# A change to a kernel

A Trainium2 kernel in raw Bass. Each change is traced through the code before it is run; then its result is given, and at the end why.

## The inputs

From the reference program:

~~~python
D_MODEL = 1024
BATCH = 1
SEQ = 256
DEPTH = 2
DEC_BATCH = 8
DEC_SEQ = 4
PAST_LEN = 2048
PAGE_SIZE = 128
N_META = 16
CONV_WIDTH = 31
D_CONV = D_MODEL
N_HEADS = D_MODEL // 64
QK_NOPE = 64
QK_ROPE = 32
V_HEAD = 64
KV_LORA = 4 * QK_NOPE
Q_LORA = D_MODEL // 2
ROPE_BASE = 10000.0
Q_BLOCK = 128
D_FF = 2816
N_EXPERTS = 8
TOP_K = 2
D_EXPERT = 7 * D_MODEL // 2
N_CONV_LAYERS = (DEPTH + 1) // 2
N_ATTN_LAYERS = DEPTH // 2
N_DENSE_LAYERS = (DEPTH + 1) // 2
N_MOE_LAYERS = DEPTH // 2
ALPHA = (2.0 * DEPTH) ** 0.25
BETA = (8.0 * DEPTH) ** -0.25
SM_SCALE = (QK_NOPE + QK_ROPE) ** -0.5
LN_EPS = 1e-5
RMS_EPS = 1e-6
kernel_name = 'conformer_mla_hybrid_decode_step'
~~~

The reference program's inputs, by name, type and shape:

~~~text
x_prompt: float32 [1, 256, 1024]
x_sample: float32 [8, 4, 1024]
state_conv: float32 [1, 8, 30, 1024]
cache_ckv: float32 [1, 160, 128, 256]
cache_krope: float32 [1, 160, 128, 32]
page_table: int32 [8, 16]
meta_tokens: float32 [16, 1024]
conv_w_in: float32 [1, 1024, 2048]
conv_b_in: float32 [1, 2048]
conv_w_dw: float32 [1, 31, 1024]
conv_b_dw: float32 [1, 1024]
conv_ln_g: float32 [1, 1024]
conv_ln_b: float32 [1, 1024]
conv_w_out: float32 [1, 1024, 1024]
mla_w_in: float32 [1, 1024, 800]
mla_g_q: float32 [1, 512]
mla_g_kv: float32 [1, 256]
mla_w_uq: float32 [1, 512, 16, 96]
mla_w_uk: float32 [1, 256, 16, 64]
mla_w_uv: float32 [1, 256, 16, 64]
mla_w_out: float32 [1, 16, 64, 1024]
ffn_w_gu: float32 [1, 1024, 5632]
ffn_w_down: float32 [1, 2816, 1024]
moe_w_router: float32 [1, 1024, 8]
moe_w_gu: float32 [1, 8, 1024, 7168]
moe_w_down: float32 [1, 8, 3584, 1024]
ln_g: float32 [2, 2, 1024]
ln_b: float32 [2, 2, 1024]
~~~

## The kernel

This version passes the check below. Parts that the changes do not touch are left out, as marked.

~~~python
from contextlib import ExitStack
import numpy as np
import concourse.bass as bass
from concourse import mybir
F32 = mybir.dt.float32
F32R = mybir.dt.float32r
I32 = mybir.dt.int32
ALU = mybir.AluOpType
ACT = mybir.ActivationFunctionType
AX = mybir.AxisListType.X
P = 128
D = 1024
DC = D // P
SEQ, N_META, DEC_B, DEC_T = 256, 16, 8, 4
T_P = SEQ + N_META
# ... lines 16 to 21 left out
HEADS, NOPE, ROPE, VH = 16, 64, 32, 64
# ... lines 23 to 26 left out
NEXP, DEXP = 8, 3584
# ... lines 28 to 34 left out
TAIL = T - TAIL0
QT = T_P - TAIL0
PE_TAPS = 15
DIAGS = 28
SLOTS = P
MAX_JOBS = 12
WIDE = 1024
STEPS = -(-DEXP // WIDE)
HALVES = [min(WIDE, DEXP - WIDE * s) // 512 for s in range(STEPS)]
JOB_UNITS = 6 * sum(HALVES)
RAW, SPLIT = 6, 3
# ... lines 46 to 52 left out
U_MOUT = U_UQ + 4
U_MOE = U_MOUT + 4
# ... lines 55 to 60 left out
    order, first = [], {}
    def add(kind, s):
        first[kind, s] = len(order)
        order.extend((kind, s, part) for part in range(2 * HALVES[s]))
# ... lines 65 to 75 left out
SILU_AFTER = {last_unit("gate", s): s for s in range(STEPS)}
HID_AFTER = {last_unit("up", s): s for s in range(STEPS)}
TURN_AFTER = {FIRST["gate", s + 1] + (1 if HALVES[s + 1] == 2 else 0): s for s in range(STEPS - 1)}
# ... lines 79 to 89 stand in the diff
        for key in pattern:
# ... lines 91 to 104 stand in the diff
    add("yy", {"y": ("down", x, d)})
    return seq
FIRST_SEQ = first_jobs_schedule()
FIRST_UNITS = [unit for unit in FIRST_SEQ if unit[0] in ("gate", "up", "down")]
assert len(FIRST_UNITS) == FIRST_JOBS * JOB_UNITS
GATES, UPS, DOWNS, TURNS = {}, {}, {}, {}
# ... lines 111 to 124 left out
SPLIT_NO = {k: i for i, k in enumerate(k for k, unit in enumerate(FIRST_UNITS) if unit[1] == "H")}
SPLIT_FIRST = len(SPLIT_NO)
# ... lines 127 to 136 stand in the diff
assert VEC_ROWS <= P
def rope_tables():
# ... lines 139 to 145 left out
def build(nc, x_prompt, x_sample, state_conv, cache_ckv, cache_krope, page_table, meta_tokens,
# ... lines 147 to 185 left out
    ones = cst("ones", [P, P])
    before = cst("before", [P, P])
# ... lines 188 to 202 left out
    gate = cv("gate", [P, 2, T])
# ... lines 204 to 207 left out
    xtok = cv("xtok", [P, 3, D])
# ... lines 209 to 279 left out
    xt = mo("xt", [P, 3, D])
# ... lines 281 to 304 left out
    jobf = mo("jobf", [P, MAX_JOBS + 2])
# ... lines 306 to 317 left out
    g_hi = me("g_hi", [P, DC, SLOTS], F32R)
    g_lo = me("g_lo", [P, DC, SLOTS], F32R)
# ... lines 320 to 322 left out
    xrow = me("xrow", [P, D])
    y_row = me("y_row", [P, D])
    gbc = me("gbc", [P, D])
# ... lines 326 to 332 stand in the diff
    lgT = sg[0:NEXP, 512:512 + T]
# ... lines 334 to 340 stand in the diff
    last_t = place("last_t", A0 + 5632, [P, 3, SLOTS])
    comb = place("comb", A0 + 7168, [P, 3 * P])
    zrow = place("zrow", A0 + 4 * ACTV + 1024, [P, D])
    y_tok = [xt[:, 0], xt[:, 1], xt[:, 2], half_p[:], sg_p[:], hh_p[:]]
    rows_in = nc.dram_tensor("rows_in", [(MAX_JOBS + 1) * SLOTS, D], F32, kind="Internal").ap()
    rows_out = nc.dram_tensor("rows_out", [(MAX_JOBS + 1) * SLOTS, D], F32, kind="Internal").ap()
    ps = ctx.enter_context(nc.psum_tensor("ps", [P, 8, 512], F32))
# ... lines 348 to 361 left out
    x_ld = sem("x_ld")
    hist_ld = sem("hist_ld")
    consts_made = sem("consts_made")
# ... lines 365 to 368 left out
    unit_used = sem("unit_used")
# ... lines 370 to 419 left out
    rt_dve = sem("rt_dve")
    rt_logits = sem("rt_logits")
    rt_act = sem("rt_act")
    rt_const = sem("rt_const")
# ... lines 424 to 426 left out
    f_gt, f_gh, f_gl, f_sm, f_sp, f_hm, f_hp, f_t, f_th, f_tl, f_ts, f_fl = [
# ... lines 428 to 432 left out
    y_st = sem("y_st")
    slots_ready = sem("slots_ready")
    rows_lo = sem("rows_lo")
    rows_sent = sem("rows_sent")
    rows_ld = sem("rows_ld")
# ... lines 438 to 493 left out
    def moe_slot_base(s):
        return 32 * len([u for u in range(U_MOE) if u % RAW == s])
# ... lines 496 to 502 stand in the diff
        if u == ROPE_U:
            o = out[:, 0:UNIT].rearrange("p (c a r b n) -> p c a r b n", c=8, a=2, r=4, b=2)
# ... lines 505 to 547 left out
    def first_raw_wait(engine, k):
        i = raw_place(k)
        if k >= SWITCH:
            engine.wait_ge(first_ready(k), moe_raw_target(k - SWITCH, 0))
        else:
            engine.wait_ge(first_ready(k), (moe_slot_base(i) if i < RAW else 0) + 16 * (k // F_RAW + 1))
    def wait_place_free(engine, k):
        q = last_in_place(k)
        engine.wait_ge(unit_used, U_MOE + (0 if q is None else q + 1))
# ... lines 557 to 564 left out
        return bass.AP(tensor=a.tensor, offset=a.offset, ap=[a.ap[0], [HIST + DEC_T, DEC_B], [1, DEC_T], [1, TAPS]])
    def tap_row(m):
        return w_dw[:, m].unsqueeze(1).unsqueeze(1).broadcast_to([P, DEC_B, DEC_T, TAPS])
    def page_of(engine, s, p):
        at = slice(s * PAGES + p, s * PAGES + p + 1) if isinstance(s, int) else bass.ds(s * PAGES + p, 1)
# ... lines 570 to 586 stand in the diff
        for b in range(2):
            sp.dma_start(hist[0:half, b], state_conv[0, 4 * b:4 * b + 4].rearrange("s t d -> (s t) d")).then_inc(hist_ld, 16)
        for u in range(2, U_GU):
            load(u)
        gu_v = f_gu.rearrange("(c p) (a j n) -> p c a j n", p=P, a=2, n=P)
        with sp.Fori(0, 3) as it:
            for r in range(6):
                u = U_GU + r
                sp.wait_ge(lo_done, it * 6 + (u - RAW + 1))
                v = slot(u, UNIT).rearrange("p (c a n) -> p c a n", c=8, a=2)
                for a in range(2):
                    sp.dma_start(v[:, :, a, :], gu_v[:, :, a, bass.ds(it * 6 + r, 1), :].rearrange("p c j n -> p c (j n)")
                                 ).then_inc(raw_ready[u % RAW], 16)
# ... lines 600 to 620 left out
        with sp.Fori(1, DEC_B // 2) as it:
            for b in range(2):
                numbers = page_numbers(it * 2 + b)
                sp.wait_ge(s_pv, it * 2 + (b - 1))
# ... lines 625 to 637 left out
            return src
        def fetch_unit(to, src, ready):
# ... lines 640 to 646 stand in the diff
            if k == 0:
                sp.wait_ge(lo_done, U_MOE)
            if k >= RAW:
                wait_place_free(sp, k)
# ... lines 651 to 657 stand in the diff
            e = sp.value_load(jobi[0:1, at], min_val=0, max_val=NEXP - 1)
            gate, down = gate_src(e), down_src(e)
            for k, (kind, s, part) in enumerate(ORDER):
                u = U_MOE + k
                if after_first and k < RAW:
                    wait_place_free(sp, len(FIRST_UNITS) + k)
                else:
                    sp.wait_ge(lo_done, j * JOB_UNITS + (SPLIT_FIRST + u - RAW + 1))
                fetch_unit(slot(u, UNIT), down(s, part) if kind == "down" else gate(kind, s, part), raw_ready[u % RAW])
# ... lines 667 to 675 stand in the diff
        sp.dma_start(y_prompt[0, P - N_META:2 * P - N_META], acc[:, 1]).then_inc(stores, 16)
        sp.wait_ge(fin_out, 3)
        sp.dma_start(y_prompt[0, 2 * P - N_META:SEQ], acc[0:QT, 2]).then_inc(stores, 16)
        sp.dma_start(y_sample.rearrange("b t d -> (b t) d"), acc[QT:TAIL, 2]).then_inc(stores, 16)
    @block.gpsimd
    def _(pool):
        nc.gpsimd.memset(ident[:], 1.0).then_inc(consts_made, 1)
        nc.gpsimd.memset(ones[:], 1.0).then_inc(consts_made, 1)
        nc.gpsimd.memset(before[:], 1.0).then_inc(consts_made, 1)
        nc.gpsimd.memset(u_p[:, :, 0:HIST], 0.0).then_inc(consts_made, 1)
        nc.gpsimd.memset(eps[:, 0:1], LN_EPS).then_inc(consts_made, 1)
        nc.gpsimd.memset(zrow[:], 0.0).then_inc(zrow_made, 1)
        nc.gpsimd.memset(eps[:, 1:2], RMS_EPS).then_inc(consts_made, 1)
        pool.wait_ge(consts_made, 6)
        nc.gpsimd.affine_select(out=ident[:], in_=ident[:], compare_op=ALU.is_equal, fill=0.0, base=0,
                                pattern=[[-1, P]], channel_multiplier=1).then_inc(consts_made, 1)
        nc.gpsimd.affine_select(out=before[:], in_=before[:], compare_op=ALU.is_gt, fill=0.0, base=0,
                                pattern=[[1, P]], channel_multiplier=-1).then_inc(consts_made, 1)
# ... lines 694 to 711 left out
        pool.wait_ge(unit_used, U_MOUT)
# ... lines 713 to 722 left out
        nc.gpsimd.memset(lt8[:], 1.0).then_inc(rt_const, 1)
        nc.gpsimd.memset(valid[:], 0.0).then_inc(rt_const, 1)
        nc.gpsimd.memset(lg[:], 0.0).then_inc(rt_const, 1)
        nc.gpsimd.iota(jobf[:], pattern=[[1, MAX_JOBS + 2]], base=0, channel_multiplier=0,
# ... lines 727 to 738 stand in the diff
        nc.gpsimd.memset(valid[0:TAIL, 2], 1.0).then_inc(rt_const, 1)
        pool.wait_ge(rt_act, 6)
        pool.wait_ge(y_st, ZERO_STORES * 16)
        pool.wait_ge(slots_ready, 1)
        for b, (t0, n) in enumerate(TB):
            for o in range(2):
                pool.indirect_dma_start(out=rows_in, out_offset=bass.IndirectOffsetOnAxis(ap=slot_i[0:n, 0, o, b:b + 1], axis=0),
# ... lines 746 to 752 stand in the diff
                       allow_small_or_imprecise_dtypes=True).then_inc(slot_made, 1)
        pool.wait_ge(f_st, 2 * FIRST_JOBS * 16)
# ... lines 755 to 761 left out
    def _(act):
        own = [0]
        def chain(ins):
            own[0] += 1
            ins.then_inc(act_own, 1)
            act.wait_ge(act_own, own[0])
        flat = [conv_b_in[0].rearrange("(r p) -> r p", p=P), ln_g.rearrange("a b (c p) -> (a b c) p", p=P),
# ... lines 769 to 774 stand in the diff
        act.dma_start(pages[:], page_table.rearrange("(o b) n -> o (b n)", o=1)).then_inc(const_ld, 16)
        def split(u, it=None, late=False):
# ... lines 777 to 779 left out
            act.wait_ge(raw_ready[u % RAW], raw_target(u) + (0 if it is None else it * 32))
            if u >= SPLIT:
                act.wait_ge(unit_used, extra + (u - SPLIT + 1))
# ... lines 783 to 786 left out
        for c in range(DC):
# ... lines 788 to 790 left out
            nc.scalar.activation(x_hi[:, c], ps[:, 4 + c % 4, 0:T], ACT.Copy).then_inc(xin_raw, 1)
        for u in range(AHEAD):
            split(u)
        act.dma_start(new_conv_s[0, :, 0:HIST - DEC_T], state_conv[0, :, DEC_T:HIST]).then_inc(stores, 16)
        def clear_rows(i):
            if i == 0:
# ... lines 797 to 803 stand in the diff
            for t in range(PE_TAPS):
                q = m * PE_TAPS + t
                if q >= DIAGS:
                    act.wait_ge(diag_used, q - DIAGS + 1)
                nc.scalar.activation(diag[:, q % DIAGS], ident[:], ACT.Copy, scale=w_dw[:, m, t:t + 1]).then_inc(diag_ready, 1)
        act.wait_ge(consts_made, 8)
        act.wait_ge(vec_ready, 1)
        act.wait_ge(taps_ready, 1)
        for m in range(8):
            split(U_CIN + m + AHEAD)
            act.wait_ge(unit_used, U_CIN + m + 1)
# ... lines 815 to 981 left out
        for i in range(4):
            at, of = tail_values(x_hi, i)
# ... lines 984 to 993 left out
        for i in range(6):
# ... lines 995 to 998 left out
            nc.scalar.activation(xt[0:n, b, 512 * hf:512 * hf + 512], ps[0:n, ROW_BANKS[i], :], ACT.Copy).then_inc(rt_act, 1)
        act.wait_ge(rt_dve, 1)
        nc.scalar.activation(tk[:, 3], tk[:, 2], ACT.Exp).then_inc(rt_act, 1)
        def y_out(j):
            act.wait_ge(unit_used, j * JOB_UNITS + (FIRST_JOBS * JOB_UNITS + U_MOE))
# ... lines 1004 to 1010 stand in the diff
        def split_moe(k, j):
            u = U_MOE + k
            act.wait_ge(raw_ready[u % RAW], moe_raw_target(RAW + k, j))
            act.wait_ge(unit_used, j * JOB_UNITS + (FIRST_JOBS * JOB_UNITS + u - SPLIT + 1))
            nc.scalar.activation(w_hi[:, u % SPLIT], raw[:, u % RAW], ACT.Copy).then_inc(hi_done, 1)
        def split_first(k):
            n = SPLIT_NO[k]
            first_raw_wait(act, k)
            act.wait_ge(unit_used, U_MOE + max([q + 1 for q in SPLIT_NO if SPLIT_NO[q] == n - F_SPLIT], default=0))
            nc.scalar.activation(w_hi[:, n % F_SPLIT], first_raw(k), ACT.Copy).then_inc(hi_done, 1)
# ... lines 1021 to 1028 stand in the diff
            gathered_upper(c)
            if c == 3:
                split_first(1)
        for k in range(len(FIRST_UNITS) + 1):
# ... lines 1033 to 1043 left out
            if e in GATES:
                x, s = GATES[e]
                act.wait_ge(unit_used, U_MOE + e + 1)
                if x == "H":
                    nc.scalar.activation(sg[:, 0:512], ps[:, 0, :], ACT.Silu)
# ... lines 1049 to 1063 stand in the diff
            if len(FIRST_UNITS) <= k + AHEAD < len(FIRST_UNITS) + AHEAD:
                split_moe(k + AHEAD - len(FIRST_UNITS), 0)
            if e in TURNS and e != ROWS_AFTER:
                x, s = TURNS[e]
                act.wait_ge(f_t, len([q for q in TURNS if q <= e]))
                if x == "H":
                    nc.scalar.activation(hT_hi[:, 0:4], ps[:, 2, :].rearrange("p (c s) -> p c s", s=SLOTS), ACT.Copy)
                    nc.scalar.activation(hT_x[:], ps[:, 3, 0:256].rearrange("p (c s) -> p c s", s=SLOTS), ACT.Copy).then_inc(f_th, 1)
# ... lines 1072 to 1074 left out
        def job(j, last=False):
            for k in range(JOB_UNITS):
# ... lines 1077 to 1087 left out
                if k - 1 in TURN_AFTER:
                    s = TURN_AFTER[k - 1]
                    act.wait_ge(m_hT, j * STEPS + (s + 1))
                    to, of = turned(s)
# ... lines 1092 to 1116 left out
    def _(v):
        V = nc.vector
        n_own = [0]
        def mark(ins):
            n_own[0] += 1
            ins.then_inc(dve, 1)
        def settle():
            v.wait_ge(dve, n_own[0])
        def chain(ins):
            mark(ins)
            settle()
# ... lines 1128 to 1423 left out
        def v_lower(s, b, g):
            v.wait_ge(s_vh, s * 4 + (g + 1))
            part = slice(4 * g, 4 * g + 4)
# ... lines 1427 to 1501 left out
        for i in range(4):
            v.wait_ge(ln_hi, DC * 3 + 4 + i + 1)
            at, of = tail_values(x_lo, i)
            V.tensor_tensor(at, of, tail_values(x_hi, i)[0].bitcast(F32), ALU.subtract).then_inc(x_split, 1)
# ... lines 1506 to 1512 left out
        def acc_start(b):
            n = TB[b][1]
            ins = V.tensor_scalar(acc[0:n, b], xt[0:n, b], ALPHA, None, ALU.mult)
            if b == 2:
                ins.then_inc(rt_dve, 1)
        def rows_lower_part(b):
# ... lines 1519 to 1525 stand in the diff
        mark(V.tensor_copy(lg[:, 0:2], ps[:, 4, 0:2 * NEXP].rearrange("p (b e) -> p b e", e=NEXP)))
        chain(V.tensor_copy(lg[0:TAIL, 2], ps[0:TAIL, 4, 2 * NEXP:3 * NEXP]))
# ... lines 1528 to 1544 left out
        V.tensor_tensor(tk[:, 2], tk[:, 1], tk[:, 0], ALU.subtract).then_inc(rt_dve, 1)
# ... lines 1546 to 1548 left out
        key, rank_e, heavy, light, sign, over, more, plain, dyn, first_row, limit_, shift = [ex[:, i] for i in range(12)]
        square, by_first, tokens = [P, NEXP, NEXP], [P, FIRST_JOBS, NEXP], [P, 3, NEXP]
        chain(V.scalar_tensor_tensor(out=key, in0=counts, scalar=float(NEXP), in1=eidx[:], op0=ALU.mult, op1=ALU.subtract))
        chain(V.tensor_tensor(cmp2[:], key.unsqueeze(1).broadcast_to(square), key.unsqueeze(2).broadcast_to(square), ALU.is_gt))
# ... lines 1553 to 1559 stand in the diff
        mark(V.scalar_tensor_tensor(out=over, in0=sign, scalar=-float(HALF), in1=counts, op0=ALU.mult, op1=ALU.add))
# ... lines 1561 to 1575 stand in the diff
        mark(V.tensor_tensor(keyt[:], position, key.unsqueeze(1).broadcast_to(tokens), ALU.is_ge))
        chain(V.scalar_tensor_tensor(out=first_row, in0=first_row, scalar=float(HALF), in1=dyn, op0=ALU.mult, op1=ALU.add))
        chain(V.tensor_tensor(shift, shift, first_row, ALU.subtract))
# ... lines 1579 to 1584 left out
        for b, (t0, n) in enumerate(TB):
            chain(V.tensor_scalar(picks[0:n, b], place_no[0:n], tk[0:n, 6, b:b + 1], None, ALU.is_equal))
            V.scalar_tensor_tensor(out=picks[0:n, b], in0=place_no[0:n], scalar=tk[0:n, 7, b:b + 1], in1=picks[0:n, b].bitcast(F32),
                                   op0=ALU.is_equal, op1=ALU.add).then_inc(rt_dve, 1)
        rows_lower_part(1)
        rows_lower_part(2)
        def job_table():
# ... lines 1592 to 1597 left out
            V.tensor_copy(jobi[:], jobf[:]).then_inc(table_ready, 1)
# ... lines 1599 to 1603 left out
        def rows_lower(n, bank):
            v.wait_ge(m_gh, n)
            V.tensor_tensor(g_lo[:], ps[:, bank:bank + 2, :].rearrange("p b (c s) -> p (b c) s", s=SLOTS), g_hi[:].bitcast(F32), ALU.subtract
                            ).then_inc(m_gl, 1)
# ... lines 1608 to 1616 stand in the diff
            V.tensor_tensor(w_lo[:, u % SPLIT], raw[:, u % RAW], w_hi[:, u % SPLIT].bitcast(F32), ALU.subtract).then_inc(lo_done, 1)
        def split_first(k):
            n = SPLIT_NO[k]
            v.wait_ge(hi_done, U_MOE + n + 1)
            V.tensor_tensor(w_lo[:, n % F_SPLIT], first_raw(k), w_hi[:, n % F_SPLIT].bitcast(F32), ALU.subtract).then_inc(lo_done, 1)
# ... lines 1622 to 1627 left out
        for k in range(len(FIRST_UNITS) + 1):
# ... lines 1629 to 1639 left out
            if e in UPS:
                x, s = UPS[e]
                v.wait_ge(unit_used, U_MOE + e + 1)
# ... lines 1643 to 1653 left out
            if e in TURNS and TURNS[e][0] == "H":
                v.wait_ge(f_th, TURN_N[TURNS[e]] + 1)
                V.tensor_tensor(hT_lo[:, 0:4], ps[:, 2, :].rearrange("p (c s) -> p c s", s=SLOTS), hT_hi[:, 0:4].bitcast(F32), ALU.subtract
                                ).then_inc(f_tl, 1)
# ... lines 1658 to 1664 stand in the diff
            chain(V.tensor_scalar(rows_f, pick_no, -1.0, minus_row[:, 0:1], ALU.min, ALU.subtract))
            mark(V.tensor_tensor(slot_of, pick_no[:, 0], pick_no[:, 1], ALU.max))
# ... lines 1667 to 1678 left out
        def job(j, last=False):
            for k in range(JOB_UNITS):
# ... lines 1681 to 1699 left out
                if k - 1 in TURN_AFTER:
                    s = TURN_AFTER[k - 1]
                    v.wait_ge(m_hTc, j * STEPS + (s + 1))
                    to, of = turned(s)
# ... lines 1704 to 1739 left out
    def _(pe):
# ... lines 1741 to 1744 left out
        def linear(u, g, nk, layout, xh, xl, it=None, first=True, last=True, free=True, chunks=None, arrive=False):
# ... lines 1746 to 1759 left out
            m.then_inc(unit_used, 1)
        def pairs(w):
# ... lines 1762 to 1769 stand in the diff
            for t0, n in TB:
                m = nc.tensor.transpose(ps[:, 4 + c % 4, t0:t0 + n], xtok[0:n, t0 // P, P * c:P * c + P], ident[0:n, 0:n])
            m.then_inc(xpose, 1)
        pe.wait_ge(tap_ld, 16)
        for c in range(DC):
            m = nc.tensor.transpose(ps[:, 3, TAPS * c:TAPS * c + TAPS], tap_rows[:, P * c:P * c + P], ident[0:TAPS, 0:TAPS])
# ... lines 1776 to 1781 stand in the diff
            for _ in range(n):
                nc.tensor.matmul(ps[:, bank, :], idle_w[:], idle_w[:].unsqueeze(1).broadcast_to([P, 4, P]), start=True, stop=True,
                                 skip_group_check=True)
# ... lines 1785 to 1793 left out
        def taps(m):
# ... lines 1795 to 1799 left out
            for t in range(PE_TAPS):
# ... lines 1801 to 1803 left out
                nc.tensor.matmul(ps[:, 6 + m % 2, 0:T_P], d, u_p[:, m, t:t + T_P], start=t == 0, stop=t == PE_TAPS - 1,
                                 skip_group_check=True).then_inc(diag_used, 1)
# ... lines 1806 to 1857 left out
        for c in range(DC):
            cs = slice(P * (c % 4), P * (c % 4) + P)
            nc.tensor.matmul(ps[HALF:HALF + HIST, 6 + c // 4, cs], u_p[:, c, T_P:T_P + HIST], ident[:], start=True, stop=True,
                             skip_group_check=True)
# ... lines 1862 to 1876 left out
        def down(i):
# ... lines 1878 to 1942 left out
        def tail_latents():
            for h in range(HEADS):
                a, r0 = h % 2, NOPE * (h % 2)
# ... lines 1946 to 1951 left out
        def scores(j):
# ... lines 1953 to 1963 left out
            for q0, n, c0 in ((0, P, 0), (P, 2 * P, P)):
                for a in range(2):
                    r0 = 32 * ((2 * j + a) % 4)
# ... lines 1967 to 1978 left out
        def turn(j):
# ... lines 1980 to 1988 left out
        def pv(j):
# ... lines 1990 to 1994 left out
            for a in range(2):
                h, r0, bank = 2 * j + a, VH * a, 6 + j % 2
# ... lines 1997 to 2051 left out
        def page_scores(s, b, g):
# ... lines 2053 to 2056 left out
            nc.tensor.matmul(ps[:, bank, q0:q0 + 4 * NQ], kr4[:, g % 2], qsr[b][:].rearrange("p a q -> p (a q)"), start=True, stop=False,
                             skip_group_check=True)
            for p in range(4):
                out = ps[:, bank, q0 + NQ * p:q0 + NQ * p + NQ]
                for c in range(RC):
                    m = nc.tensor.matmul(out, kt[:, g % 2, p, P * c:P * c + P], qs[b][:, c], start=False, stop=c == RC - 1,
                                         skip_group_check=True)
# ... lines 2064 to 2080 left out
        def turn_outputs(s):
# ... lines 2082 to 2084 left out
            nc.tensor.matmul(ps[:, 5, 2 * NQ:3 * NQ], o_sb[:, LORA:LORA + 1].broadcast_to([P, P]), fold[:], start=True, stop=True,
                             skip_group_check=True).then_inc(s_fin, 1)
# ... lines 2087 to 2118 left out
        for h in range(HEADS):
            r0 = VH * (h % 2)
# ... lines 2121 to 2159 left out
        def plain_pair(out, x, w, start, stop):
            for a in range(2):
                m = nc.tensor.matmul(out(a), x, w(a), start=start, stop=stop, skip_group_check=True)
            return m
# ... lines 2164 to 2194 left out
        def half_rows(bank, n):
            return lambda a: ps[HALF * a:HALF * a + HALF, bank, 0:n]
        def columns(w, c0, n):
            return lambda a: w[:, c0 + n * a:c0 + n * a + n]
# ... lines 2199 to 2210 left out
        def large_unit(k, kind, s, part):
            w = first_raw(k)
            first_raw_wait(pe, k)
            for q in range(2 if kind == "down" else 4):
                if kind == "down":
                    c = 2 * part + q
                    at = HALF * (c // 2)
                    plain_pair(half_rows(6, 512), hT_x[:, c % 2, at:at + HALF], columns(w, WIDE * q, 512),
                               s == 0 and c == 0, s == 2 * STEPS - 2 and c == 3)
                else:
# ... lines 2221 to 2227 stand in the diff
                wh, wl = w_hi[:, SPLIT_NO[k] % F_SPLIT, at], w_lo[:, SPLIT_NO[k] % F_SPLIT, at]
                if kind == "down":
# ... lines 2230 to 2235 left out
        def small_unit(k, kind, x, s, part):
            w, n = first_raw(k), wide(x, s)
            if kind == "down":
                for q in range(2):
                    c = 2 * part + q
                    at = HALF * (c // (2 * n))
                    m = plain_pair(half_rows(7, 512), hT_s[:, c % (2 * n), at:at + HALF], columns(w, WIDE * q, 512),
                                   s == 0 and c == 0, s == STEPS - 1 and c == 4 * n - 1)
# ... lines 2244 to 2250 stand in the diff
        for kind, x, s, part in FIRST_SEQ:
            if kind == "turn":
                turn_first(x, s)
                continue
            if kind == "rows":
                pe.wait_ge(rows_ld, 16)
# ... lines 2257 to 2260 left out
                    gather(c)
            if kind == "up" and part == 0 and k in TURNED_BEFORE:
                pe.wait_ge(f_tl, TURNED_BEFORE[k][0])
# ... lines 2264 to 2271 stand in the diff
                last_job = pe.value_load(jobi[0:1, MAX_JOBS + 1:MAX_JOBS + 2], min_val=NEXP - FIRST_JOBS - 1, max_val=MAX_JOBS - FIRST_JOBS - 1)
            if x == "H":
# ... lines 2274 to 2277 left out
            m.then_inc(unit_used, 1)
            k += 1
        def job(j, last=False):
            for k, (kind, s, part) in enumerate(ORDER):
# ... lines 2282 to 2285 left out
                if kind == "gate" and part == 0 and s >= 1:
                    pe.wait_ge(m_sg, j * STEPS + s)
                if kind == "up" and part == 0 and s >= 1:
                    pe.wait_ge(m_h, j * STEPS + s)
# ... lines 2290 to 2321 left out
                if k == NEXT_AFTER and not last:
                    pe.wait_ge(rows_ld, j * 16 + 32)
# ... lines 2324 to 2334 left out
        for b, (t0, n) in enumerate(TB):
            for h in range(2):
                if h == 1 and b == 0:
                    pe.wait_ge(last_dve, 1 + 3 + 1)
                m = nc.tensor.matmul(ps[0:n, COMB_BANKS[b] + h, :], comb[:, t0:t0 + n], y_row[:, 512 * h:512 * h + 512],
                                     start=True, stop=True, skip_group_check=True)
            m.then_inc(last_pe, 1)
    ctx.close()
STORES = 1 + 8 + 4
ZERO_STORES = MAX_JOBS + 1 + MAX_JOBS - NEXP + 3
_INS = ['x_prompt', 'x_sample', 'state_conv', 'cache_ckv', 'cache_krope', 'page_table', 'meta_tokens',
        'conv_w_in', 'conv_b_in', 'conv_w_dw', 'conv_b_dw', 'conv_ln_g', 'conv_ln_b', 'conv_w_out',
        'mla_w_in', 'mla_g_q', 'mla_g_kv', 'mla_w_uq', 'mla_w_uk', 'mla_w_uv', 'mla_w_out',
        'ffn_w_gu', 'ffn_w_down', 'moe_w_router', 'moe_w_gu', 'moe_w_down', 'ln_g', 'ln_b']
_OUTS = [(1, SEQ, D), (DEC_B, DEC_T, D), (1, 1, HIST, D), (1, DEC_B, HIST, D), (1, 1, T_P, LORA), (1, 1, T_P, ROPE),
         (1, DEC_B, DEC_T, LORA), (1, DEC_B, DEC_T, ROPE)]
def kernel(**inputs):
# ... lines 2352 to 2356 left out
    for name, a in [(n, np.ascontiguousarray(inputs[n])) for n in _INS] + [("cos_t", cos_t), ("sin_t", sin_t)]:
        arrays["in_" + name] = a
        args.append(nc.dram_tensor("in_" + name, a.shape, mybir.dt.from_np(a.dtype), kind="ExternalInput").ap())
    for i, shape in enumerate(_OUTS):
        args.append(nc.dram_tensor(f"out_{i}", shape, F32, kind="ExternalOutput").ap())
# ... lines 2362 to 2364 left out
~~~

## The check

Each version is built for the chip and then run in the instruction-level simulator with its race detector on. The run must end, and the outputs must be finite and agree with the reference within bounds. A version can fail by a data race, a semaphore race, a deadlock, NaN or inf, wrong values, a read of memory that it has not written, or a refusal by the build. The simulator fills memory that was never written with NaN and refuses most reads of bytes that still belong to an earlier tile.

## Change 1, to the kernel above

~~~diff
--- before.py
+++ after.py
@@ -79,11 +79,17 @@
 TURN_AFTER[FIRST["down", STEPS - 2] + 1] = STEPS - 1
 NEXT_AFTER = last_unit("up", STEPS - 1)
 HALF = SLOTS // 2
-FIRST_JOBS = 3
+SMALL_AFTER = (2, 2, 1, 2, 2, 1, 2)
+FIRST_JOBS = 4
+SMALL = "ABC"
 def wide(x, s):
     return 1 if x == "H" else HALVES[s]
 def first_jobs_schedule():
-    small = [(x, d) for x in "AB" for d in range(STEPS)]
+    small = [(x, d) for x in SMALL for d in range(STEPS)]
+    phases, left_h, left_s = [], [("H", h) for h in range(2 * STEPS - 1)], list(small)
+    for n in SMALL_AFTER:
+        phases += [left_h.pop(0)] + [left_s.pop(0) for _ in range(n)]
+    assert not left_h and not left_s
     seq = []
     def add(pattern, stages):
         left = {key: [stage + (part,) for part in range(2 * wide(*stage[1:]))] for key, stage in stages.items()}
@@ -91,14 +97,17 @@
             if left.get(key):
                 seq.append(left[key].pop(0))
         assert not any(left.values())
-    for h in range(2 * STEPS - 1):
-        stages = {"g": ("gate", "H", h), "u": ("up", "H", h)}
-        if h:
-            stages["y"] = ("down",) + small[h - 1]
-        add("gygyuyuy", stages)
-        seq.append(("turn", "H", h, 0))
-        add("aaaadbbbbd", {"a": ("gate",) + small[h], "b": ("up",) + small[h], "d": ("down", "H", h)})
-        seq.append(("turn",) + small[h] + (0,))
+    for n, (x, d) in enumerate(phases[:-1]):
+        before = phases[n - 1] if n else None
+        if x == "H":
+            stages = {"g": ("gate", x, d), "u": ("up", x, d)}
+            if before:
+                stages["y"] = ("down",) + before
+            add("gygyuyuy", stages)
+        else:
+            add("aaaadbbbbd" if before[0] == "H" else "aayyaabbyybb", {"a": ("gate", x, d), "b": ("up", x, d),
+                                                                      "d" if before[0] == "H" else "y": ("down",) + before})
+        seq.append(("turn", x, d, 0))
     x, d = small[-1]
     add("aayybbyy", {"a": ("gate", x, d), "b": ("up", x, d), "y": ("down",) + small[-2]})
     seq += [("turn", x, d, 0), ("rows", x, d, 0)]
@@ -127,10 +136,13 @@
 SWITCH = len(FIRST_UNITS) - RAW
 F_RAW, F_SPLIT = 8, 2
 TABLE_AT = 8
-PLACES = 5 * HALF
-FLUSHED = {"A": 0, "H": 1, "B": 2}
-assert SWITCH % F_RAW == 0 and JOB_UNITS % RAW == 0 and SPLIT_FIRST % F_SPLIT == 0
-assert sorted(FLUSHED, key=lambda x: max(k for k, unit in DOWNS.items() if unit[0] == x)) == ["A", "H", "B"]
+PLACES = SLOTS + FIRST_JOBS * HALF
+FIRST_ROWS = SMALL + "H"
+LEAST_OUT = PLACES + (NEXP - FIRST_JOBS) * SLOTS
+LAST_DOWNS = {k: x for k, (x, s) in DOWNS.items() if s == (2 * STEPS - 2 if x == "H" else STEPS - 1)}
+FLUSHED = {x: i for i, x in enumerate(LAST_DOWNS.values())}
+FLUSH_BEFORE = {"B": "A", "C": "B"}
+assert SWITCH % RAW == 0 and JOB_UNITS % RAW == 0 and SPLIT_FIRST % F_SPLIT == 0
 VEC_N = [2 * DC, 4 * DC, 4 * DC, DC, DC, DC, QLORA // P, RC]
 VEC_AT = [(sum(VEC_N[:i]), n) for i, n in enumerate(VEC_N)]
 VEC_ROWS = sum(VEC_N)
@@ -326,7 +338,7 @@
     bbc = me("bbc", [P, D])
     sqt = place("sqt", A0, [P, D])
     gx = Region(A0 + ACTV + 24 * KB, Z0)
-    g_s = gx("g_s", [P, 3, DC, HALF])
+    g_s = gx("g_s", [P, FIRST_JOBS, DC, HALF])
     sgx = gx("sgx", [P, 256])
     hhx = gx("hhx", [P, 256])
     place_no = sg[:, 0:PLACES]
@@ -334,7 +346,7 @@
     GATHER_HI, GATHER_LO = (4, 6, 2), (5, 7, 3)
     COMB_BANKS = (0, 2, 6)
     ADD_AFTER = {12: (0,), 19: (1,), 25: (2,), JOB_UNITS - 2: (3, 4, 5)}
-    y_s = {x: xt[:, i, 0:512] for i, x in enumerate("ABH")}
+    y_s = {x: xt[:, i % 3, 512 * (i // 3):512 * (i // 3) + 512] for i, x in enumerate(FIRST_ROWS)}
     stat = place("stat", A0 + 4 * KB, [P, 3, 4])
     lastw = place("lastw", A0 + 4352, [P, 12, 3])
     slot_no = place("slot_no", A0 + 4608, [P, SLOTS])
@@ -496,7 +508,7 @@
     def moe_raw_target(k, j):
         u = U_MOE + k
         first = (u % RAW - U_MOE) % RAW
-        in_first = 16 * SWITCH // F_RAW
+        in_first = 16 * len([q for q in range(SWITCH) if q % F_RAW == u % RAW])
         return moe_slot_base(u % RAW) + in_first + 16 * ((k - first) // RAW + 1) + j * (16 * JOB_UNITS // RAW)
     ROPE_U = U_MIN + 3
     def split_copies(u, out, src):
@@ -570,17 +582,14 @@
         return engine.value_load(pages[0:1, at], min_val=0, max_val=cache_ckv.shape[1] - 1)
     @block.sync
     def _(sp):
-        xt = [(xtok[0:N_META, 0], meta_tokens), (xtok[N_META:P, 0], x_prompt[0, 0:P - N_META]),
-              (xtok[:, 1], x_prompt[0, P - N_META:2 * P - N_META]),
-              (xtok[0:QT, 2], x_prompt[0, 2 * P - N_META:SEQ]),
-              (xtok[QT:TAIL, 2], x_sample.rearrange("b t d -> (b t) d"))]
-        for o, i in xt:
-            sp.dma_start(o, i).then_inc(x_ld, 16)
+        sp.dma_start(xtok[N_META:P, 0], x_prompt[0, 0:P - N_META]).then_inc(x_ld, 16)
+        sp.dma_start(xtok[:, 1], x_prompt[0, P - N_META:2 * P - N_META]).then_inc(x_ld, 16)
         def load(u):
             if u >= RAW:
                 sp.wait_ge(lo_done, u - RAW + 1)
             for o, i in unit_loads(u):
                 sp.dma_start(o, i).then_inc(raw_ready[u % RAW], 16)
+        sp.wait_ge(x_ld, 5 * 16)
         load(0)
         load(1)
         half = HIST * 4
@@ -640,7 +649,7 @@
             sp.dma_start(to.rearrange("p (c n) -> p c n", n=512 if src.shape[-1] == 512 else WIDE), src).then_inc(ready, 16)
         sp.wait_ge(ranked, 1)
         gates, downs = {}, {}
-        for i, x in enumerate("HAB"):
+        for i, x in enumerate("H" + SMALL):
             e = sp.value_load(first_i[0:1, i:i + 1], min_val=0, max_val=NEXP - 1)
             gates[x], downs[x] = gate_src(e), down_src(e)
         for k, (kind, x, s, part) in enumerate(FIRST_UNITS):
@@ -651,7 +660,7 @@
             fetch_unit(first_raw(k), downs[x](s, part, x == "H") if kind == "down" else gates[x](kind, s, part, x == "H"), first_ready(k))
             if k == RAW + 4:
                 sp.wait_ge(rows_sent, 6 * 16)
-                sp.dma_start(xrow[:], rows_in[5 * HALF:7 * HALF]).then_inc(rows_ld, 16)
+                sp.dma_start(xrow[:], rows_in[PLACES:PLACES + SLOTS]).then_inc(rows_ld, 16)
         sp.wait_ge(table_ready, 1)
         n_jobs = sp.value_load(jobi[0:1, MAX_JOBS:MAX_JOBS + 1], min_val=NEXP - FIRST_JOBS, max_val=MAX_JOBS - FIRST_JOBS)
         def fetch_job(j, at, next_rows, after_first=False):
@@ -667,9 +676,9 @@
                 if k == RAW + 2:
                     sp.wait_ge(m_g, j + 1)
                     sp.dma_start(xrow[:], rows_in[next_rows]).then_inc(rows_ld, 16)
-        fetch_job(0, slice(0, 1), slice(7 * HALF, 7 * HALF + SLOTS), after_first=True)
+        fetch_job(0, slice(0, 1), slice(PLACES + SLOTS, PLACES + 2 * SLOTS), after_first=True)
         with sp.Fori(1, n_jobs) as j:
-            fetch_job(j, bass.ds(j, 1), bass.ds(j * SLOTS + 7 * HALF, SLOTS))
+            fetch_job(j, bass.ds(j, 1), bass.ds(j * SLOTS + (PLACES + SLOTS), SLOTS))
         sp.wait_ge(fin_out, 1)
         sp.dma_start(y_prompt[0, 0:P - N_META], acc[N_META:P, 0]).then_inc(stores, 16)
         sp.wait_ge(fin_out, 2)
@@ -727,12 +736,12 @@
                        allow_small_or_imprecise_dtypes=True).then_inc(rt_const, 1)
         nc.gpsimd.iota(eidx[:], pattern=[[1, NEXP]], base=0, channel_multiplier=0,
                        allow_small_or_imprecise_dtypes=True).then_inc(rt_const, 1)
-        for i, r in enumerate((0, NEXP - 2, NEXP - 1)):
+        for i, r in enumerate((0,) + tuple(range(NEXP - len(SMALL), NEXP))):
             nc.gpsimd.memset(pick[:, i:i + 1], float(r)).then_inc(rt_const, 1)
         pool.wait_ge(ln_scaled, DC * 4)
         nc.gpsimd.iota(place_no, pattern=[[1, PLACES]], base=0, channel_multiplier=0,
                        allow_small_or_imprecise_dtypes=True).then_inc(rt_const, 1)
-        pool.wait_ge(rt_const, 9)
+        pool.wait_ge(rt_const, 6 + FIRST_JOBS)
         nc.gpsimd.affine_select(out=lt8[:], in_=lt8[:], compare_op=ALU.is_gt, fill=0.0, base=0,
                                 pattern=[[1, NEXP], [-1, NEXP]], channel_multiplier=0).then_inc(rt_const, 1)
         nc.gpsimd.memset(valid[:, 0:2], 1.0).then_inc(rt_const, 1)
@@ -746,7 +755,7 @@
                                         in_=xt[0:n, b], in_offset=None).then_inc(rows_sent, 16)
         for x in FLUSHED:
             pool.wait_ge(f_fl, FLUSHED[x] + 1)
-            r0 = SLOTS + HALF * "ABH".index(x)
+            r0 = SLOTS + HALF * FIRST_ROWS.index(x)
             for a in range(2):
                 pool.dma_start(rows_out[r0:r0 + HALF, 512 * a:512 * a + 512], y_s[x][HALF * a:HALF * a + HALF]).then_inc(f_st, 16)
         nc.gpsimd.iota(slot_no[:], pattern=[[1, SLOTS]], base=0, channel_multiplier=0,
@@ -769,6 +778,9 @@
                 ln_b.rearrange("a b (c p) -> (a b c) p", p=P), conv_b_dw[0].rearrange("(r p) -> r p", p=P),
                 conv_ln_g[0].rearrange("(r p) -> r p", p=P), conv_ln_b[0].rearrange("(r p) -> r p", p=P),
                 mla_g_q[0].rearrange("(r p) -> r p", p=P), mla_g_kv[0].rearrange("(r p) -> r p", p=P)]
+        act.dma_start(xtok[0:N_META, 0], meta_tokens).then_inc(x_ld, 16)
+        act.dma_start(xtok[0:QT, 2], x_prompt[0, 2 * P - N_META:SEQ]).then_inc(x_ld, 16)
+        act.dma_start(xtok[QT:TAIL, 2], x_sample.rearrange("b t d -> (b t) d")).then_inc(x_ld, 16)
         act.dma_start(tap_rows, conv_w_dw[0]).then_inc(tap_ld, 16)
         for src, (r, n) in zip(flat, VEC_AT):
             act.dma_start(vrow[r:r + n], src).then_inc(vec_ld, 16)
@@ -797,7 +809,7 @@
                 act.wait_ge(zrow_made, 1)
             to = [rows_in[SLOTS * b:SLOTS * b + SLOTS] for b in range(MAX_JOBS + 1)]
             to += [rows_out[SLOTS * b:SLOTS * b + SLOTS] for b in range(NEXP + 1, MAX_JOBS + 1)]
-            to += [rows_out[0:SLOTS], rows_out[(2 * NEXP - 1) * HALF:(2 * NEXP + 1) * HALF], rows_out[(2 * NEXP + 1) * HALF:(2 * NEXP + 2) * HALF]]
+            to += [rows_out[0:SLOTS], rows_out[LEAST_OUT:NEXP * SLOTS], rows_out[NEXP * SLOTS:(NEXP + 1) * SLOTS]]
             for o in to[i::5]:
                 act.dma_start(o, zrow[0:o.shape[0]]).then_inc(y_st, 16)
         def diagonals(m):
@@ -1004,7 +1016,7 @@
             act.wait_ge(y_st, j * 16 + ZERO_STORES * 16)
             nc.scalar.activation(y_row[:], ps[:, 4:6, :].rearrange("p b n -> p (b n)"), ACT.Copy).then_inc(m_yc, 1)
             act.wait_ge(m_yc, j + 1)
-            act.dma_start(rows_out[bass.ds(j * SLOTS + 5 * HALF, SLOTS)], y_row[:]).then_inc(y_st, 16)
+            act.dma_start(rows_out[bass.ds(j * SLOTS + PLACES, SLOTS)], y_row[:]).then_inc(y_st, 16)
         def rows_upper(n, bank):
             act.wait_ge(m_g, n)
             nc.scalar.activation(g_hi[:], ps[:, bank:bank + 2, :].rearrange("p b (c s) -> p (b c) s", s=SLOTS), ACT.Copy).then_inc(m_gh, 1)
@@ -1021,8 +1033,8 @@
         def gathered_upper(c):
             act.wait_ge(f_gt, turned_upper_rows(c))
             of = ps[:, GATHER_HI[c % 3]]
-            nc.scalar.activation(g_hi[:, c], of[:, 3 * HALF:PLACES], ACT.Copy)
-            nc.scalar.activation(g_s[:, :, c], of[:, 0:3 * HALF].rearrange("p (x n) -> p x n", x=3), ACT.Copy).then_inc(f_gh, 1)
+            nc.scalar.activation(g_hi[:, c], of[:, FIRST_JOBS * HALF:PLACES], ACT.Copy)
+            nc.scalar.activation(g_s[:, :, c], of[:, 0:FIRST_JOBS * HALF].rearrange("p (x n) -> p x n", x=FIRST_JOBS), ACT.Copy).then_inc(f_gh, 1)
         act.wait_ge(lo_done, U_MOE)
         split_first(0)
         for c in range(DC):
@@ -1049,15 +1061,13 @@
                     nc.scalar.activation(sgx[:], ps[:, 1, 0:256], ACT.Silu).then_inc(f_sm, 1)
                 else:
                     nc.scalar.activation(sg_p[:, 0:narrow(s)], ps[:, 0, 0:narrow(s)], ACT.Silu).then_inc(f_sp, 1)
-            if e in DOWNS and DOWNS[e] in (("A", STEPS - 1), ("B", STEPS - 1)):
-                x, s = DOWNS[e]
-                act.wait_ge(rows_sent, 6 * 16)
-                act.wait_ge(rt_dve, 5)
+            if e in LAST_DOWNS:
+                x = LAST_DOWNS[e]
+                if FLUSHED[x] == 0:
+                    act.wait_ge(rows_sent, 6 * 16)
+                    act.wait_ge(rt_dve, 5)
                 act.wait_ge(unit_used, U_MOE + e + 1)
-                nc.scalar.activation(y_s[x], ps[:, 7, :], ACT.Copy).then_inc(f_fl, 1)
-            if e in DOWNS and DOWNS[e] == ("H", 2 * STEPS - 2):
-                act.wait_ge(unit_used, U_MOE + e + 1)
-                nc.scalar.activation(y_s["H"], ps[:, 6, :], ACT.Copy).then_inc(f_fl, 1)
+                nc.scalar.activation(y_s[x], ps[:, 6 if x == "H" else 7, :], ACT.Copy).then_inc(f_fl, 1)
             for ahead in (2, 3) if k == 0 else (3,):
                 if k + ahead in SPLIT_NO:
                     split_first(k + ahead)
@@ -1519,7 +1529,7 @@
             n = TB[b][1]
             v.wait_ge(rt_act, 2 * b + 2)
             V.tensor_tensor(xt_lo[0:n, b], xt[0:n, b], xt_hi[0:n, b].bitcast(F32), ALU.subtract).then_inc(rows_lo, 1)
-        v.wait_ge(rt_const, 12)
+        v.wait_ge(rt_const, 9 + FIRST_JOBS)
         v.wait_ge(rt_pe, 1)
         V.tensor_copy(lgT, ps[0:NEXP, 2, 0:T]).then_inc(rt_logits, 1)
         v.wait_ge(rt_pe, 3)
@@ -1553,7 +1563,7 @@
         chain(V.reduce_sum(rank_e, cmp2[:], AX))
         mark(V.tensor_tensor(picked[:], rank_e.unsqueeze(1).broadcast_to(by_first), pick[:].unsqueeze(2).broadcast_to(by_first), ALU.is_equal))
         mark(V.tensor_scalar(heavy, rank_e, 0.0, None, ALU.is_equal))
-        chain(V.tensor_scalar(light, rank_e, float(NEXP - 2), None, ALU.is_ge))
+        chain(V.tensor_scalar(light, rank_e, float(NEXP - len(SMALL)), None, ALU.is_ge))
         mark(V.tensor_tensor(picked[:], picked[:], eidx[:].unsqueeze(1).broadcast_to(by_first), ALU.mult))
         chain(V.tensor_tensor(sign, heavy, light, ALU.subtract))
         mark(V.reduce_sum(first_f[:], picked[:], AX))
@@ -1561,15 +1571,15 @@
         chain(V.tensor_scalar(plain, sign, 0.0, None, ALU.is_equal))
         V.tensor_copy(first_i[:], first_f[:]).then_inc(ranked, 1)
         mark(V.tensor_scalar(more, over, float(2 * SLOTS), None, ALU.is_gt))
-        mark(V.scalar_tensor_tensor(out=first_row, in0=rank_e, scalar=-float(NEXP - 2), in1=light, op0=ALU.add, op1=ALU.mult))
+        mark(V.scalar_tensor_tensor(out=first_row, in0=rank_e, scalar=-float(NEXP - len(SMALL)), in1=light, op0=ALU.add, op1=ALU.mult))
         chain(V.tensor_scalar(limit_, sign, float(HALF), float(SLOTS), ALU.mult, ALU.add))
         mark(V.scalar_tensor_tensor(out=jobs[:], in0=over, scalar=float(SLOTS), in1=more, op0=ALU.is_gt, op1=ALU.add))
-        mark(V.scalar_tensor_tensor(out=first_row, in0=heavy, scalar=2.0, in1=first_row, op0=ALU.mult, op1=ALU.add))
+        mark(V.scalar_tensor_tensor(out=first_row, in0=heavy, scalar=float(len(SMALL)), in1=first_row, op0=ALU.mult, op1=ALU.add))
         chain(V.scalar_tensor_tensor(out=key, in0=plain, scalar=float(4 * T), in1=limit_, op0=ALU.mult, op1=ALU.add))
         chain(V.tensor_tensor(jobs[:], jobs[:], plain, ALU.add))
         chain(V.tensor_tensor(cmp2[:], jobs[:].unsqueeze(1).broadcast_to(square), lt8[:], ALU.mult))
         chain(V.reduce_sum(starts[:], cmp2[:], AX))
-        chain(V.tensor_scalar(dyn, starts[:], float(SLOTS), float(FIRST_JOBS * SLOTS - HALF), ALU.mult, ALU.add))
+        chain(V.tensor_scalar(dyn, starts[:], float(SLOTS), float(PLACES), ALU.mult, ALU.add))
         mark(V.tensor_tensor(shift, dyn, limit_, ALU.subtract))
         chain(V.tensor_tensor(dyn, dyn, plain, ALU.mult))
         position = ps[:, 4, 0:3 * NEXP].rearrange("p (b e) -> p b e", b=3)
@@ -1608,9 +1618,9 @@
         def gathered_lower(c):
             v.wait_ge(f_gt, turned_lower_rows(c))
             of = ps[:, GATHER_LO[c % 3]]
-            V.tensor_copy(g_lo[:, c], of[:, 3 * HALF:PLACES])
+            V.tensor_copy(g_lo[:, c], of[:, FIRST_JOBS * HALF:PLACES])
             v.wait_ge(f_gh, c + 1)
-            V.tensor_tensor(g_s[:, :, c], of[:, 0:3 * HALF].rearrange("p (x n) -> p x n", x=3), g_s[:, :, c], ALU.add).then_inc(f_gl, 1)
+            V.tensor_tensor(g_s[:, :, c], of[:, 0:FIRST_JOBS * HALF].rearrange("p (x n) -> p x n", x=FIRST_JOBS), g_s[:, :, c], ALU.add).then_inc(f_gl, 1)
         def split_moe(k, j):
             u = U_MOE + k
             v.wait_ge(hi_done, j * JOB_UNITS + (SPLIT_FIRST + u + 1))
@@ -1658,7 +1668,7 @@
         minus_row, pick_no, pick_w, first_w, rows_f = [lastw[:, 0], lastw[:, 1:3], lastw[:, 3:5], lastw[:, 5:7], lastw[:, 7:9]]
         slot_of, slot_w = lastw[:, 9], lastw[:, 10]
         def last_places():
-            chain(V.tensor_scalar(minus_row[:, 0:1], jobf[:, MAX_JOBS:MAX_JOBS + 1], -float(SLOTS), -float(5 * HALF), ALU.mult, ALU.add))
+            chain(V.tensor_scalar(minus_row[:, 0:1], jobf[:, MAX_JOBS:MAX_JOBS + 1], -float(SLOTS), -float(PLACES), ALU.mult, ALU.add))
             chain(V.tensor_scalar(pick_no, tk[:, 6:8], minus_row[:, 0:1], float(SLOTS), ALU.add, ALU.add))
             mark(V.scalar_tensor_tensor(out=pick_w, in0=pick_no, scalar=0.0, in1=tk[:, 4:6], op0=ALU.is_ge, op1=ALU.mult))
             mark(V.scalar_tensor_tensor(out=first_w, in0=pick_no, scalar=0.0, in1=tk[:, 4:6], op0=ALU.is_lt, op1=ALU.mult))
@@ -1762,8 +1772,12 @@
             v = w.rearrange("p (c a n) -> p c a n", c=8, a=2)
             return lambda k, o: v[:, k, o, :]
         X = (lambda k: x_hi[:, k], lambda k: x_lo[:, k])
+        def warm(n):
+            for _ in range(n):
+                nc.tensor.matmul(ps[:, 0, :], ones[:], ones[:].unsqueeze(1).broadcast_to([P, 4, P]), start=True, stop=True, skip_group_check=True)
+        pe.wait_ge(consts_made, 8)
+        warm(3)
         pe.wait_ge(x_ld, 5 * 16)
-        pe.wait_ge(consts_made, 8)
         for c in range(DC):
             if c >= 4:
                 pe.wait_ge(xpose_free, c - 3)
@@ -1776,6 +1790,7 @@
         m.then_inc(taps_turned, 1)
         pe.wait_ge(vec_ld, 8 * 16)
         nc.tensor.transpose(ps[:, 2, 0:VEC_ROWS], vrow[0:VEC_ROWS], ident[0:VEC_ROWS, 0:VEC_ROWS]).then_inc(vec_turned, 1)
+        warm(4)
         def sum_up(bank, src, first, last):
             return nc.tensor.matmul(ps[:, bank, 0:T], ones[:], src, start=first, stop=last, skip_group_check=True)
         def idle(n, bank):
@@ -2221,7 +2236,7 @@
                     c = 4 * part + q
                     if kind == "gate" and s == 0:
                         pe.wait_ge(f_gl, c + 1)
-                    plain_pair(half_rows(1 if kind == "gate" else 3, 256), g_s[:, 2, c], columns(w, 512 * q, 256), c == 0, c == DC - 1)
+                    plain_pair(half_rows(1 if kind == "gate" else 3, 256), g_s[:, len(SMALL), c], columns(w, 512 * q, 256), c == 0, c == DC - 1)
             pe.wait_ge(lo_done, U_MOE + SPLIT_NO[k] + 1)
             for i in range(4):
                 at = slice(512 * i, 512 * i + 512)
@@ -2244,7 +2259,7 @@
             else:
                 for q in range(4 // n):
                     c = (4 // n) * part + q
-                    m = plain_pair(half_rows(0 if kind == "gate" else 2, 256 * n), g_s[:, "AB".index(x), c], columns(w, 512 * n * q, 256 * n),
+                    m = plain_pair(half_rows(0 if kind == "gate" else 2, 256 * n), g_s[:, SMALL.index(x), c], columns(w, 512 * n * q, 256 * n),
                                    c == 0, c == DC - 1)
             return m
         k = 0
@@ -2264,8 +2279,8 @@
                 pe.wait_ge(f_ts, TURNED_BEFORE[k][1])
             if kind == "down" and part == 0:
                 pe.wait_ge(f_tl if x == "H" else f_ts, TURN_N[x, s] + 1)
-            if kind == "down" and part == 0 and x == "B" and s == 0:
-                pe.wait_ge(f_fl, FLUSHED["A"] + 1)
+            if kind == "down" and part == 0 and s == 0 and x in FLUSH_BEFORE:
+                pe.wait_ge(f_fl, FLUSHED[FLUSH_BEFORE[x]] + 1)
             if k == TABLE_AT:
                 pe.wait_ge(table_ready, 1)
                 n_jobs = pe.value_load(jobi[0:1, MAX_JOBS:MAX_JOBS + 1], min_val=NEXP - FIRST_JOBS, max_val=MAX_JOBS - FIRST_JOBS)
~~~

### Trace

1. The diff, hunk by hunk.
- Constants: `FIRST_JOBS` 3 to 4, `SMALL = "ABC"`, `SMALL_AFTER`, new phase list.
- Schedule loop rewritten over `phases`.
- `PLACES`, `FIRST_ROWS`, `LEAST_OUT`, `LAST_DOWNS`, `FLUSHED`, `FLUSH_BEFORE`; the assert moves to `SWITCH % RAW`.
- `g_s` grows from 3 to 4 slices; `y_s` takes four halves of `xt`.
- `in_first` counted per slot of `raw_ready`.
- SP keeps two `x_ld` loads and waits for 80; three loads move to ACT.
- SP: four experts read from `first_i`; `rows_in` offsets from `PLACES`.
- Pool: four `pick` memsets, `rt_const` wait, `r0`.
- ACT: zero stores, `y_out` offset, gather copies, flushes on `f_fl`.
- DVE: `rt_const` wait, routing constants, `gathered_lower`, `last_places`.
- PE: `warm(3)`, `warm(4)` into bank 0, `g_s` indices, `f_fl` waits.

2. Unit counts. `STEPS` = 4, `HALVES` = [2,2,2,1], `JOB_UNITS` = 42. H has 7 stages × 3 kinds × 2 parts = 42 units; each small job has 3 × (4+4+4+2) = 42. The total 168 = 4 × 42 meets the assert. `SWITCH` = 162, 162 % 6 = 0. `SPLIT_FIRST` = 42, even. `sum(SMALL_AFTER)` = 12 = `len(small)`, so both lists empty out.

3. Phases: H0 A0 A1 H1 A2 A3 H2 B0 H3 B1 B2 H4 B3 C0 H5 C1 H6 C2 C3. Each phase places the down of the one before. "gygyuyuy" holds 2 g, 2 u, 4 y; "aaaadbbbbd" holds 4, 4, 2; "aayyaabbyybb" holds 4, 4, 4. All cover their stages. The loop ends at C2; the tail takes C3 (2 gate, 2 up) with the down of `small[-2]` = C2 (4), then the down of C3. Every down appears once.

4. Is any down accumulator shared? Bank 7 serves the small downs with `start` at `s == 0 and c == 0`. Downs in order: A0..A3 (A3 in phase H2), B0 (phase H3)..B3 (phase C0), C0 (phase H5)..C3. The groups do not interleave. `LAST_DOWNS` order: A, B, H (down H6 in phase C2), C, so `FLUSHED` = A0, B1, H2, C3, taking `DOWNS` as one key per stage in unit order (its lines are left out). PE waits `f_fl` ≥ 1 before B0's down and ≥ 2 before C0's; ACT increments once per flush in that order. Bank 7 is released by those waits.

5. New pattern, a small phase after a small phase. In A1: gate, gate, down A0, down A0, gate, gate, up, up, down, down, up, up. Gate writes bank 0 at once after the turn of A0; the turn needs the hidden values, which need the Silu read of bank 0, so that read is behind. The up of A1 writes bank 2 under `TURNED_BEFORE` waits on `f_tl` and `f_ts`; the down waits `f_ts` ≥ `TURN_N + 1`. Does the turn of A1 overwrite `hT_s` while A0's down reads it? The copy follows the turn on PE, and the turn follows all downs of A0; the Trainium skill, "PSUM — Partial Sum Buffer", states that matmuls complete in program order. The lines that build `TURNED_BEFORE` and `turn_first` are left out.

6. `raw_ready` targets. For q in 0..161, residue 0 and 1 mod 8 occur 21 times, residues 2..7 occur 20 times. `first_raw_wait` before `SWITCH` uses `k // F_RAW + 1`, giving 21 for k = 160, 161. `in_first` now counts 21 for slots 0, 1 and 20 for slots 2..5, which agrees. With the old 120, each slot gave 15 = 120/8, the same as the old formula. `moe_raw_target(k - SWITCH)` picks slot `(U_MOE + k - 162) % 6`; ACT's `split_moe` uses `RAW + k`, one load later. `raw_place`, `first_raw` and `last_in_place` are left out; whether they follow a `SWITCH` that is not a multiple of 8 cannot be shown, though `wait_place_free` goes by the last user of the place.

7. Rows. `PLACES` = 128 + 256 = 384 (old 320). First rows: A, B, C at 0, 64, 128; heavy at 3 × 64 = 192 with limit 192, so 192..383. Overflow jobs start at 384, matching `dyn` (old 3 × 128 − 64 = 320). Gather: columns 0:256 go to `g_s` (H is slice 3, rows 192..255), 256:384 to `g_hi`; 384 ≤ 512 fits a bank and `sg[:, 0:384]` stays below `lgT` at 512. Flush rows: `r0` = 128, 192, 256, 320, ending at 384, the same +128 offset as before. Largest fetch: j = 7 reads rows 1408..1535 of 1664.

8. Zero stores of `rows_out`. `LEAST_OUT` = 384 + 4 × 128 = 896; stores cover 0:128, 896:1024, 1024:1152, and 1152 upward. Count: 13 + 4 + 3 = 20 = `ZERO_STORES`. With the least `n_jobs` = 4, `y_out` may write only three jobs if the last stays on chip, rows 384..767. Is 768:896 then unwritten? In the passing code five jobs, four stored, reach 320 + 512 = 832 and zeros begin at 960: the same gap of one job. `last_places` maps slots ≥ (n_jobs − 1) × 128 + 384 into the last job, and the clamp `min -1, subtract minus_row` redirects those reads to row n_jobs × 128 + 383; for 4 jobs that is 895. The old value was 959, also one below the zero start, so a further offset lies in lines left out.

9. `n_jobs` bounds 4..8. Four plain experts give at least 4. Total picks are 2 × 304 = 608; 8 jobs are likely enough for ordinary routing.

10. `rt_const`. Pool increments: 3 memsets, 2 iotas, 4 picks, 1 iota = 10 = 6 + 4. Three more give 13 = 9 + 4. Both waits sit at full counts. `pick`, `picked`, `first_f`, `first_i` are declared in lines left out; a width of 3 would be refused at build.

11. `x_ld`. Five DMAs from two queues, total 80; SP and PE both wait for 80, the full sum, so no partial count passes. ACT issues its three before any wait, so SP's new wait cannot cycle.

12. `warm`. `ones` is written under `consts_made`; 8 increments are 6 memsets and 2 selects, and `warm(3)` follows that wait. Output is 512 fp32 columns, one bank. The opening transposes use banks 2..7, not 0. Later bank-0 writes follow on PE in order and begin with their own `start`. No printed reader of bank 0 is active that early.

13. `y_s`. A, B, C use `xt[:, i, 0:512]`, H uses `xt[:, 0, 512:1024]`. Readers of `xt` are the scatters (`rows_sent` 96) and DVE (`rt_dve` 5); the first flush waits for both, and later flushes come after those waits on ACT's queue. Pool waits `f_st` ≥ 128 for eight stores. `g_s` grows by 2 KiB per partition to 8 KiB, plus 2 KiB for `sgx`, `hhx`; `Z0` is left out.

14. No printed line gives a certain fault. Counts, offsets and bounds agree. The open risks are the back-to-back small phases, whose bank-2 and `sg_p` waits lie partly in unseen lines, and the region size. The riskiest printed new access is C0's down into bank 7, closed by `pe.wait_ge(f_fl, FLUSHED[FLUSH_BEFORE[x]] + 1)`. The forecast is a pass, with a data race as the next likeliest outcome.

Verdict before the run: it passes the check (chance of passing: 62 in 100).

### Result

The version passed the check. It also gave the right result on a Trainium2 chip.

## Why change 1 passed

A near version failed with a data race:

~~~text
RaceCondition: Single-core race (core 0)
WRITE(rows_out) without proper synchronization with prior op WRITE(rows_out) that updates y_st to 80, but this WRITE only waited on y_st >= 0. Both are SDMA packets (numbered per (queue, engine) ring, over the whole run, in the order their producers registered them): prior is packets on HWDGE queue of Activation (qActDynamicHW) engines 0,1,2,3,4,5,6,7,8,9,10,11,12,13,14,15 (#18 on engine 0); current is packets on HWDGE queue of Activation (qActDynamicHW) engines 0,1,2,3,4,5,6,7,8,9,10,11,12,13,14,15 (#30 on engine 0): the two DMAs spray these bytes over their engines differently (or the simula [cut]
[cut]
~~~

From that version to this one:

~~~diff
--- before.py
+++ after.py
@@ -139,4 +139,5 @@
 PLACES = SLOTS + FIRST_JOBS * HALF
 FIRST_ROWS = SMALL + "H"
+LEAST_OUT = PLACES + (NEXP - FIRST_JOBS) * SLOTS
 LAST_DOWNS = {k: x for k, (x, s) in DOWNS.items() if s == (2 * STEPS - 2 if x == "H" else STEPS - 1)}
 FLUSHED = {x: i for i, x in enumerate(LAST_DOWNS.values())}
@@ -808,6 +809,6 @@
                 act.wait_ge(zrow_made, 1)
             to = [rows_in[SLOTS * b:SLOTS * b + SLOTS] for b in range(MAX_JOBS + 1)]
-            to += [rows_out[SLOTS * b:SLOTS * b + SLOTS] for b in range(NEXP - 1, MAX_JOBS + 1)]
-            to += [rows_out[0:SLOTS], rows_out[(2 * NEXP - 1) * HALF:(2 * NEXP + 1) * HALF], rows_out[(2 * NEXP + 1) * HALF:(2 * NEXP + 2) * HALF]]
+            to += [rows_out[SLOTS * b:SLOTS * b + SLOTS] for b in range(NEXP + 1, MAX_JOBS + 1)]
+            to += [rows_out[0:SLOTS], rows_out[LEAST_OUT:NEXP * SLOTS], rows_out[NEXP * SLOTS:(NEXP + 1) * SLOTS]]
             for o in to[i::5]:
                 act.dma_start(o, zrow[0:o.shape[0]]).then_inc(y_st, 16)
@@ -2356,5 +2357,5 @@
     ctx.close()
 STORES = 1 + 8 + 4
-ZERO_STORES = MAX_JOBS + 1 + MAX_JOBS - NEXP + 5
+ZERO_STORES = MAX_JOBS + 1 + MAX_JOBS - NEXP + 3
 _INS = ['x_prompt', 'x_sample', 'state_conv', 'cache_ckv', 'cache_krope', 'page_table', 'meta_tokens',
         'conv_w_in', 'conv_b_in', 'conv_w_dw', 'conv_b_dw', 'conv_ln_g', 'conv_ln_b', 'conv_w_out',
~~~

The fourth first job moves `PLACES` from 320 to 384 and lowers the least `n_jobs` to 4, and the zero stores into `rows_out` were moved with them. `clear_rows` issues `to[i::5]` with no wait between the DMAs, so those ranges must be disjoint. In this version they are: 0:128, `LEAST_OUT:NEXP * SLOTS` = 896:1024, 1024:1152, then blocks 9 to 12 = 1152:1664. With 13 `rows_in` blocks that is 13 + 4 + 3 = 20 = `ZERO_STORES`.

The near version began the blocks at `NEXP - 1`, adding 896:1024 and 1024:1152, but kept the old 960:1088 and 1088:1152. Rows 960:1152 were then written twice. Its message reports two writes of `rows_out` from the Activation queue, the later having waited on `y_st` ≥ 0. A `y_st` of 80 is five stores, and `y_out` waits for `ZERO_STORES * 16`, so both are zero stores; the rows are not named.

The rule is in the Trainium skill, "DMA: Bandwidth & Descriptors": sharing a queue does not order two DMAs' writes; only the completion semaphore does. In the original kernel the two old ranges were safe because the blocks began at 1152. Both racing writes carry zeros, so harm on a chip is unlikely (not run).

The trace in hindsight. The forecast was right. Step 8 bore most on it: it listed the zero ranges 0:128, 896:1024, 1024:1152 and 1152 upward and counted 20, but tested them for a gap, not for overlap; the listed ranges do not overlap. Step 8 is wrong about the gap of one job. `y_out(j)` waits until `unit_used` covers the first jobs and j more, and writes at `j * SLOTS + PLACES`. By that wait j = 0 is the heavy job's last 128 rows, 384:512, and j = 1 to 3 are the three stored jobs, 512:896, which end at `LEAST_OUT`; the calls of `y_out` are left out. The further offset that step 8 placed in left-out lines is the printed `float(SLOTS)` in `pick_no`. Step 6 rested on unseen `raw_place` and `last_in_place`, step 5 on `TURNED_BEFORE` and `turn_first`, step 4 on an assumed order of `DOWNS`, step 10 on unseen widths, step 13 on `Z0`. The pass settles the widths, the region size and the ordering doubts for these inputs; other routing counts were not run.

To carry over. When row offsets of a DRAM scratch tensor move and several DMAs fill it with no semaphore wait between them, write out each range in numbers and check overlap as well as gaps, even for equal data on one queue. Recount the constant that the later wait uses against the number of DMAs.
